# A change to a kernel

A Trainium2 kernel in raw Bass. Each change is traced through the code before it is run; then its result is given, and at the end why.

## The inputs

From the reference program:

~~~python
D_MODEL = 1024
BATCH = 1
SEQ = 256
DEPTH = 2
N_MIXERS = 2
N_META = 16
GDN_HEADS = 8
GDN_HEAD_DIM = 128
GDN_WIDTH = GDN_HEADS * GDN_HEAD_DIM
GDN_CONV = 4
CHUNK = 64
META_PAD = (-N_META) % CHUNK
SC_WIDTH = D_MODEL
SC_CONV = 3
D_FF = 2816
FFN_CONV = 3
N_LAYERS_A = (DEPTH + 1) // 2
N_LAYERS_B = DEPTH // 2
ALPHA = (2.0 * DEPTH) ** 0.25
BETA_INIT = (8.0 * DEPTH) ** -0.25
LN_EPS = 1e-5
RMS_EPS = 1e-6
L2_EPS = 1e-6
Q_BLOCK = 128
P_DIM = 256
MLA_HEADS = 8
MLA_NOPE = 64
MLA_ROPE = 32
MLA_V = 64
Q_LORA = 256
KV_LORA = 256
ROPE_BASE = 10000.0
SB_HEADS = 8
SB_DIM = 64
FOX_HEADS = 16
FOX_DIM = 64
D_FF_2 = ((-(-8 * D_MODEL // 3)) + 255) // 256 * 256
DEEPNORM_ALPHA = (2.0 * DEPTH) ** 0.25
DEEPNORM_BETA = (8.0 * DEPTH) ** -0.25
N_EVEN = (DEPTH + 1) // 2
N_ODD = DEPTH // 2
IN_A = Q_LORA + KV_LORA + MLA_ROPE
IN_B = 3 * SB_HEADS * SB_DIM
IN_C = 3 * FOX_HEADS * FOX_DIM + FOX_HEADS
MIX_A = MLA_HEADS * MLA_V + SB_HEADS * SB_DIM
def setup_inputs(seed=0):
    out = dict(first_inputs(seed))
    for name, value in second_inputs(seed + 1).items():
        if name != "x":
            out[name + "_2"] = value
    return out
def setup_inputs(seed=0):
    import zlib
    import numpy as np
    out = dict(_drawn_inputs(seed))
    spreads = {}
    factors = {'a_norm': 8.0, 'a_q_norm_2': 8.0, 'a_kv_norm_2': 8.0, 'ple_b_gate_2': 8.0}
    for name, (base, spread) in spreads.items():
        noise = np.random.default_rng([zlib.crc32(name.encode()), seed]).standard_normal(out[name].shape)
        drawn = base * np.exp(spread * noise) if base else spread * noise
        out[name] = __import__('jax').numpy.asarray(drawn.astype(out[name].dtype))
    for name, factor in factors.items():
        out[name] = (out[name] * factor).astype(out[name].dtype)
    return out
~~~

## The kernel

This version passes the check below. Parts that the changes do not touch are left out, as marked.

~~~python
from contextlib import ExitStack
import numpy as np
import concourse.bass as bass
from concourse import mybir
F32 = mybir.dt.float32
F32R = mybir.dt.float32r
ALU = mybir.AluOpType
ACT = mybir.ActivationFunctionType
AX = mybir.AxisListType.X
P = 128
D = 1024
KT = D // P
SEQ, META = 256, 16
L = SEQ + META
FF = 2816
FT = FF // P
HEADS_A = 8
CH = 64
# ... lines 19 to 23 left out
RING = 4
# ... lines 25 to 30 left out
U = {}
NU = 0
for _n, _c in _SIZES:
    U[_n] = NU
# ... lines 35 to 41 left out
    PC[_n] = NPC
    NPC += _c
# ... lines 44 to 50 stand in the diff
        at[name] = n
        n += c
    return at, n
CA, NCA = _columns(_CONST_A)
CB, NCB = _columns(_CONST_B)
NEG = -1.0e30
DOWN_ORDER = [4, 5, 6, 7, 0, 1, 2, 3]
def build(nc, w, h0, par, ca, cb, pin, out):
    with ExitStack() as ctx:
        sems = {}
        def S(name):
            if name not in sems:
                sems[name] = ctx.enter_context(nc.semaphore(name))
            return sems[name]
        def sb(name, shape, dt=F32, where=ctx):
            return where.enter_context(nc.sbuf_tensor(name, shape, dt))
# ... lines 67 to 80 left out
        bank = [ctx.enter_context(nc.psum_tensor(f"bank{i}", [P, 512], F32)) for i in range(8)]
        acc, misc = bank[:4], bank[4:]
        def C(name, rows=slice(0, P), n=None):
            n = dict(_CONST_A)[name] if n is None else n
            return con[rows, CA[name]:CA[name] + n]
# ... lines 86 to 96 left out
        with ExitStack() as gdn:
# ... lines 98 to 101 left out
            X = sb("X", [P, NPAIR, HEADS_A, CH], where=gdn)
# ... lines 103 to 109 left out
            eg_last = sb("eg_last", [P, NCH, 8], where=gdn)
# ... lines 111 to 113 left out
        av = sb("av", [P, 2, N_MIX])
        con_b = sb("con_b", [P, NCB])
# ... lines 116 to 125 stand in the diff
            a_lo = sb("a_lo", [P, FT, N_FFN0], F32R, where=ffn)
        with ExitStack() as ple:
            pp = sb("pp", [P, KT, SEQ], where=ple)
        with ExitStack() as att:
            c_hi = sb("c_hi", [P, 4, SEQ], F32R, where=att)
            c_lo = sb("c_lo", [P, 4, SEQ], F32R, where=att)
# ... lines 132 to 147 stand in the diff
        block = ctx.enter_context(nc.Block())
        def halves(t):
            return [slice(0, 64)] if t == 0 else [slice(0, 64), slice(64, 128)]
        def rows_of(t):
            return slice(0, 64) if t == 0 else slice(0, P)
        PAIR_AT = [0, CH, 3 * CH]
        def proj_out(gate, j):
            pair = (acc[(gate + 2) % RING], acc[(gate + 3) % RING]) if j == 0 else (misc[2], misc[3])
# ... lines 156 to 165 left out
        def _(sp):
# ... lines 167 to 180 left out
            for m in range(KT):
                sp.wait_ge(S("ple_h"), KT + m + 1)
# ... lines 183 to 196 left out
        def at(t, j, cols=slice(None)):
            return t[:, j, cols] if isinstance(j, int) else t[:, bass.ds(j, 1), cols].rearrange("p a n -> p (a n)")
        @block.tensor
        def _(pe):
# ... lines 201 to 284 left out
            for t in range(NPAIR):
# ... lines 286 to 295 left out
                for hd in range(HEADS_A):
                    for n, rows in enumerate(halves(t)):
                        cols = slice(PAIR_AT[t] + 64 * n, PAIR_AT[t] + 64 * n + 64)
# ... lines 299 to 304 left out
                cols = slice(PAIR_AT[t], PAIR_AT[t] + P)
# ... lines 306 to 360 left out
            for c in range(NCH):
                t, rows, cols = chunk_of(c)
# ... lines 363 to 368 left out
            for c in range(NCH):
                t, rows, cols = chunk_of(c)
# ... lines 371 to 411 left out
            def tokens(u0, tiles, xh, xl, banks):
                n = tiles // 2
                for j in range(n):
# ... lines 415 to 417 left out
                    for i in range(2):
                        for kk in range(2):
                            k = 2 * j + kk
                            wc = slice(kk * 512, kk * 512 + 512)
                            tk = slice(i * P, i * P + P)
# ... lines 423 to 443 left out
            pe.wait_ge(S("acc_used"), U["m_sbv"])
            tokens(U["m_sbv"], KT, x_hi, x_lo, acc)
            pe.wait_ge(S("c_ready"), 4)
            pe.wait_ge(S("acc_used"), U["m_uq"])
# ... lines 448 to 453 left out
            def scores_mla(hd):
                o = misc[hd % 2]
                kq = (k_m[0:96, hd, :], q_m[0:96, hd, :])
                pe.matmul(o[:, 0:128], kq[1][:, 0:P], kq[0][:, 0:P], start=True, stop=True)
# ... lines 458 to 474 stand in the diff
                    pe.wait_ge(S("sm_probs"), g + 1)
                    if g >= 2:
                        pe.wait_ge(S("sm_turned_copied"), g - 1)
                    o = misc[2 + hd % 2]
                    for j in range(3):
                        mm = pe.transpose(o[:, j * P:j * P + P], prob[:, g % 2, j * P:j * P + P], C("ident"))
                    mm.then_inc(S("sm_turned"), 1)
                def times_v(hd):
                    g = base + hd
                    pe.wait_ge(S("sm_turned_copied"), g + 1)
                    rows = slice(64 * (hd % 2), 64 * (hd % 2) + 64)
                    ob = acc[(hd // 2) % 4]
# ... lines 487 to 494 stand in the diff
                for hd in range(n + 1):
                    if hd + 2 < n:
                        score(hd + 2)
                    if hd < n:
                        turn(hd)
                    if hd >= 1:
                        times_v(hd - 1)
            o_base = [0]
            pe.wait_ge(S("acc_used"), U["m_out"])
            pe.wait_ge(S("con_b_in"), 16)
# ... lines 505 to 553 stand in the diff
                panels(up, 2 * FT, SEQ, True)
                down(dn, SEQ)
                def project(j):
                    if j == 0:
                        pe.wait_ge(S("p_split"), 1)
                        pe.wait_ge(S("acc_used"), proj)
# ... lines 560 to 565 left out
            panels(U["f_qk"], 16, SEQ)
# ... lines 567 to 577 stand in the diff
            panels(U["f_out"], 8, SEQ, True)
# ... lines 579 to 581 left out
        def _(act):
            A = nc.scalar.activation
            def split(u, s):
# ... lines 585 to 590 left out
                A(w_hi[:, slot, :], raw[:, slot, :], ACT.Copy).then_inc(S("hi_ready"), 1)
            def ahead(u, s):
                split(u + RING, s + RING)
            x_sets = [0]
            def layer_norm(n, N):
# ... lines 596 to 600 left out
                A(std[:, 0, 0:N], misc[1][:, 0:N], ACT.Sqrt, bias=eps[:, 0:1], scale=1.0 / D).then_inc(S("ln_std"), 1)
                for k in range(KT):
                    act.wait_ge(S("ln_scaled"), KT * n + k + 1)
                    A(x_hi[:, k, 0:N], r[:, k, 0:N], ACT.Identity, bias=par_col(f"ln_b{n}", k)).then_inc(S("x_hi"), 1)
# ... lines 605 to 610 left out
            for k in range(4):
                act.wait_ge(S(f"h0_in{k // 2}"), 16)
                A(x_hi[:, 2 * k:2 * k + 2, :], h[:, 2 * k:2 * k + 2, :], ACT.Copy).then_inc(S("x_hi"), 1)
# ... lines 614 to 634 left out
            tk = lambda i: tok[:, i, :, :]
# ... lines 636 to 682 left out
            for c in range(NCH):
                t, rows, cols = chunk_of(c)
# ... lines 685 to 715 left out
            def up_phase(u0, N, conv):
                base = ups[0] * FT
                cbase = sum(up_conv[:ups[0]]) * FT
                def pair(u, s, j):
# ... lines 720 to 723 left out
                    if conv is not None:
                        A(cv[:, par, 0:N - 2], acc[g][:, 0:N - 2], ACT.Copy, scale=par_col(conv, j * 3)).then_inc(S("ffn_tap0"), 1)
# ... lines 726 to 735 left out
                    A(at(a_hi, j, slice(0, M)), av[:, par, 0:M], ACT.Copy).then_inc(S("a_hi"), 1)
# ... lines 737 to 745 left out
            def b_tile(u, s, j):
                act.wait_ge(S("unit_done"), u + 1)
                act.wait_ge(S("b_cx"), j)
                A(av[:, 0, 0:N_FFN0], acc[s % RING][:, 0:N_FFN0], ACT.Copy).then_inc(S("b_c"), 1)
# ... lines 750 to 758 left out
            for k in range(4):
                A(x_hi[:, 2 * k:2 * k + 2, 0:N_B], r[:, 2 * k:2 * k + 2, 0:N_B], ACT.Copy).then_inc(S("x_hi"), 1)
            x_hi_n[0] += 4
            out_phase(U["b_out"], 8)
            layer_norm(2, N_B)
# ... lines 764 to 769 stand in the diff
                u = U["m_in"] + j
# ... lines 771 to 774 left out
            for j in range(2):
                act.wait_ge(S("c_sum"), j + 1)
                A(std[:, j, 0:SEQ], misc[j][:, 0:SEQ], ACT.Sqrt, bias=eps[:, 1:2], scale=1.0 / 256).then_inc(S("c_std"), 1)
            for j in range(4):
                act.wait_ge(S("c_normed"), j + 1)
                A(c_hi[:, j, :], r[:, 4 + j, 0:SEQ], ACT.Copy).then_inc(S("c_hi"), 1)
            act.wait_ge(S("acc_used"), U["m_sbqk"])
# ... lines 782 to 789 stand in the diff
                act.wait_ge(S("unit_done"), u + 1)
                ahead(u, u)
            A(v_s[:, 0, :], acc[0][:, :], ACT.Copy).then_inc(S("acc_used"), 2)
            A(v_s[:, 1, :], acc[1][:, :], ACT.Copy).then_inc(S("acc_used"), 2)
            for j in range(2):
                u = U["m_uq"] + j
                act.wait_ge(S("unit_done"), u + 1)
                for m in range(4):
                    A(q_m[0:64, 4 * j + m, :], (acc, misc)[j][m][0:64, 0:SEQ], ACT.Copy).then_inc(S("q_nope"), 1)
# ... lines 799 to 804 left out
            a.then_inc(S("acc_used"), 1)
# ... lines 806 to 809 left out
            A(v_m[:, 1, :], misc[1][:, :], ACT.Copy).then_inc(S("acc_used"), 1)
            ahead(u, u)
            def softmax_heads(n, base, ob):
                for hd in range(n):
                    g = base + hd
                    act.wait_ge(S("sm_max"), g + 1)
# ... lines 816 to 823 stand in the diff
                after(base + n - 1, n - 1, ob)
                o_high(n // 2 - 1, ob, pv(base + n))
            def after(g, hd, ob):
                act.wait_ge(S("sm_turned"), g + 1)
                if g >= 2:
                    act.wait_ge(S("pv_done"), pv(g - 1))
                A(probT[:, g % 2, :], misc[2 + hd % 2][:, 0:384], ACT.Copy).then_inc(S("sm_turned_copied"), 1)
                if hd % 2 and hd >= 3:
                    o_high(hd // 2 - 1, ob, pv(g - 1))
            def pv(g):
                return g if g <= 8 else g + 8
            def o_high(m, ob, pvs):
# ... lines 836 to 873 stand in the diff
                for j in range(2):
                    u = proj + j
                    act.wait_ge(S("unit_done"), u + 1)
                    if i == 1 and j == 0:
                        act.wait_ge(S("ple_h"), KT)
                    for m in range(4):
                        a = A(pp[:, 4 * j + m, :], proj_out(gate, j)[m], ACT.Copy)
                    a.then_inc(S("acc_used"), 1)
                    ahead(u, u)
                for m in range(KT):
                    u = gate + m
                    act.wait_ge(S("unit_done"), u + 1)
                    if m >= 2:
                        act.wait_ge(S("ple_h"), KT * i + m - 1)
                    A(sl[:, m % 2, 0:SEQ], acc[u % RING][:, 0:SEQ], ACT.Sigmoid, bias=par_col(f"ple_b{i}", m)).then_inc(S("acc_used"), 1)
                    ahead(u, u)
            ffn_and_ple(0, 5, U["up2"], U["down2"], U["proj0"], U["gate0"])
            act.wait_ge(S("ple_h"), KT)
            act.wait_ge(S("unit_done"), U["gate0"] + 8)
            for k in range(4):
                A(x_hi[:, 2 * k:2 * k + 2, 0:SEQ], h[:, 2 * k:2 * k + 2, 0:SEQ], ACT.Copy).then_inc(S("x_hi"), 1)
# ... lines 895 to 897 left out
            A(fl[0:16, 0, :], acc[u % RING][0:16, 0:SEQ], ACT.Identity, bias=prm[0:16, PC["b_f"]:PC["b_f"] + 1]).then_inc(S("acc_used"), 1)
            ahead(u, u)
# ... lines 900 to 907 stand in the diff
            act.wait_ge(S("f_act"), 1)
            A(fl[0:16, 1, :], fl[0:16, 1, :], ACT.Exp, scale=-1.0).then_inc(S("f_act"), 1)
# ... lines 910 to 923 stand in the diff
            layer_norm(6, SEQ)
            ffn_and_ple(1, 7, U["up3"], U["down3"], U["proj1"], U["gate1"])
        @block.vector
        def _(dve):
# ... lines 928 to 930 left out
            def split(u, s):
# ... lines 932 to 935 left out
                V.tensor_tensor(w_lo[:, slot, :], raw[:, slot, :], w_hi[:, slot, :].bitcast(F32), ALU.subtract).then_inc(S("lo_ready"), 1)
            def ahead(u, s):
                split(u + RING, s + RING)
# ... lines 939 to 944 left out
            def layer_norm(n, N):
                dve.wait_ge(S("ln_sum"), n + 1)
                mean = misc[0][:, 0:N].unsqueeze(1).to_broadcast([P, 2, N])
                for j in range(4):
                    t = r[:, 2 * j:2 * j + 2, 0:N]
                    V.scalar_tensor_tensor(out=t, in0=mean, scalar=-1.0 / D, in1=t, op0=ALU.mult, op1=ALU.add).then_inc(S("ln_centred"), 1)
# ... lines 951 to 953 left out
                for k in range(KT + 1):
# ... lines 955 to 957 left out
                    if k >= 1:
# ... lines 959 to 961 left out
                        V.scalar_tensor_tensor(out=x_lo[:, m, 0:N], in0=r[:, m, 0:N], scalar=par_col(f"ln_b{n}", m), in1=x_hi[:, m, 0:N].bitcast(F32), op0=ALU.add, op1=ALU.subtract).then_inc(S("x_ready"), 1)
# ... lines 963 to 974 left out
            dve.sem_inc(S("acc_used"), 1)
# ... lines 976 to 985 left out
                dve.sem_inc(S("acc_used"), 1)
# ... lines 987 to 989 left out
            tk = lambda i: tok[:, i, :, :]
# ... lines 991 to 1062 left out
            for lv in range(6):
                for t in range(NPAIR):
# ... lines 1065 to 1068 left out
                    mask = con[pr, CA["levels"] + lv * CH:CA["levels"] + lv * CH + CH].unsqueeze(1).to_broadcast([pr.stop, HEADS_A, CH])
# ... lines 1070 to 1110 left out
            for c in range(NCH):
                t, rows, cols = chunk_of(c)
# ... lines 1113 to 1116 left out
            for c in range(NCH):
                t, rows, cols = chunk_of(c)
# ... lines 1119 to 1166 left out
            def up_phase(u0, N, conv):
                base = ups[0] * FT
                cbase = sum(up_conv[:ups[0]]) * FT
                def pair(u, s, j):
# ... lines 1171 to 1185 left out
                    dve.sem_inc(S("acc_used"), 2)
# ... lines 1187 to 1212 left out
                dve.sem_inc(S("acc_used"), 3)
# ... lines 1214 to 1224 left out
            V.tensor_tensor(p_lo[:, :, :, :], p_raw[:, :, :, :], p_hi[:, :, :, :].bitcast(F32), ALU.subtract).then_inc(S("p_split"), 1)
            rope_rows, swap_rows = slice(64, 96), slice(96, 128)
            ropes = [0]
            def rope(dst, ps):
                n = ropes[0]
                a, b = rope_t[rope_rows, 0, :], rope_t[rope_rows, 1, :]
                V.tensor_tensor(a, ps[swap_rows, 0:SEQ], CBv("rope", swap_rows), ALU.mult)
                V.tensor_tensor(b, ps[rope_rows, 0:SEQ], CBv("rope", rope_rows), ALU.mult).then_inc(S("rope_parts"), 1)
# ... lines 1233 to 1235 left out
            dve.wait_ge(S("con_b_in"), 16)
            for j in range(5):
                u = U["m_in"] + j
                dve.wait_ge(S("unit_done"), u + 1)
                if j < 4:
                    dve.wait_ge(S("c_sq"), j + 1)
                    V.tensor_copy(r[:, j, 0:SEQ], acc[u % RING][:, 0:SEQ]).then_inc(S("acc_used"), 1)
                else:
                    rope(rope_t[rope_rows, 0, :], acc[u % RING]).then_inc(S("acc_used"), 1)
                    dve.wait_ge(S("acc_used"), u + 1)
                    V.tensor_copy(k_m[rope_rows, :, :], rope_t[rope_rows, 0, :].unsqueeze(1).to_broadcast([32, 8, SEQ])).then_inc(S("k_rope"), 1)
# ... lines 1247 to 1253 left out
                    V.scalar_tensor_tensor(out=r[:, 4 + 2 * j + m, 0:SEQ], in0=r[:, 2 * j + m, 0:SEQ], scalar=par_col("q_norm" if j == 0 else "kv_norm", m), in1=sd, op0=ALU.mult, op1=ALU.mult).then_inc(S("c_normed"), 1)
            for j in range(4):
# ... lines 1256 to 1263 stand in the diff
                for m in range(4):
                    a = rope(q_m[rope_rows, 4 * j + m, :], (acc, misc)[j][m])
# ... lines 1266 to 1268 left out
                dve.sem_inc(S("acc_used"), 1)
                dve.sem_inc(S("uq_read"), 1)
                ahead(u, u)
            ahead(U["m_ukn"], U["m_ukn"])
# ... lines 1273 to 1279 stand in the diff
                    if hd < n:
# ... lines 1281 to 1297 stand in the diff
                        V.reciprocal(stat[:, pb, 1, :], stat[:, pb, 1, :]).then_inc(S("sm_recip"), 1)
                        dve.wait_ge(S("sm_recip"), g + 1)
                        V.tensor_scalar(prob[:, pb, 0:128], prob[:, pb, 0:128], stat[:, pb, 1, 0:1], None, ALU.mult)
                        V.tensor_scalar(prob[:, pb, 128:384], prob[:, pb, 128:384], stat[:, pb, 1, 1:2], None, ALU.mult).then_inc(S("sm_probs"), 1)
                    if hd >= 5 and hd % 2 == 1:
                        o_low((hd - 5) // 2, ob)
                for m in (n // 2 - 2, n // 2 - 1):
                    o_low(m, ob)
            def o_low(m, ob):
# ... lines 1307 to 1331 stand in the diff
            residual(U["m_out"], SEQ, 0)
            layer_norm(4, SEQ)
            def ffn_and_ple(i, n, up, dn, proj, gate):
                up_phase(up, SEQ, None)
                down_phase(dn, SEQ, 0)
# ... lines 1337 to 1339 left out
                for m in range(KT):
                    u = gate + m
                    dve.wait_ge(S("acc_used"), u + 1)
                    g = sl[:, m % 2, 0:SEQ]
                    link(V.tensor_tensor(g, g, pp[:, m, :], ALU.mult))
                    V.tensor_tensor(h[:, m, 0:SEQ], h[:, m, 0:SEQ], g, ALU.add).then_inc(S("ple_h"), 1)
                    ahead(u, u)
                dve.wait_ge(S("ple_h"), KT * (i + 1))
            ffn_and_ple(0, 5, U["up2"], U["down2"], U["proj0"], U["gate0"])
# ... lines 1349 to 1355 stand in the diff
            link(V.tensor_tensor_scan(fl[0:16, 3, :], fl[0:16, 0, :], fl[0:16, 2, :], 0.0, ALU.mult, ALU.add))
# ... lines 1357 to 1364 stand in the diff
            layer_norm(6, SEQ)
            ffn_and_ple(1, 7, U["up3"], U["down3"], U["proj1"], U["gate1"])
        @block.gpsimd
        def _(pool):
            pool.sem_inc(S("a_ready"), 2)
            def layer_norm(n, N):
                for k in range(KT):
                    pool.wait_ge(S("ln_scaled"), KT * n + k + 1)
                    nc.gpsimd.tensor_scalar(h[:, k, 0:N], r[:, k, 0:N], par_col(f"ln_b{n}", k), None, ALU.add).then_inc(S("ln_h"), 1)
            def low_parts(n, N):
                with pool.Fori(0, FT // 2) as i:
                    for b in range(2):
                        j = i * 2 + b
                        pool.wait_ge(S("a_hi"), j + (n * FT + 1))
                        nc.gpsimd.tensor_tensor(at(a_lo, j, slice(0, N)), av[:, b, 0:N],
                                                at(a_hi, j, slice(0, N)).bitcast(F32), ALU.subtract).then_inc(S("a_ready"), 1)
            layer_norm(0, N_MIX)
            low_parts(0, N_FFN0)
            layer_norm(1, N_FFN0)
# ... lines 1384 to 1393 stand in the diff
    a = np.zeros((P, NCA), np.float32)
    def put(into, cols, name, value):
        into[:, cols[name]:cols[name] + value.shape[1]] = value
    full = np.arange(P)[None, :]
# ... lines 1398 to 1422 left out
    inv = (1.0 / (np.float32(10000.0) ** (np.arange(0, dim, 2, dtype=np.float32) / np.float32(dim)))).astype(np.float32)
    ang = np.arange(SEQ, dtype=np.float32)[None, :] * inv[:, None]
    cos, sin = np.cos(ang).astype(np.float32), np.sin(ang).astype(np.float32)
    rope = np.zeros((P, SEQ), np.float32)
# ... lines 1427 to 1436 stand in the diff
    def panel(u, m):
        t = np.zeros((D, P), np.float32)
        t[:, :m.shape[1]] = m
        w[u] = t.reshape(KT, P, P).transpose(1, 0, 2).reshape(P, D)
# ... lines 1441 to 1470 left out
    rope = np.zeros((D, P), np.float32)
# ... lines 1472 to 1493 left out
def _parameters(v):
    par = np.zeros((P, NPC), np.float32)
    def put(name, a):
        t = a.reshape(-1, P, a.shape[1]).transpose(1, 0, 2).reshape(P, -1)
        par[:, PC[name]:PC[name] + t.shape[1]] = t
# ... lines 1499 to 1537 left out
~~~

## The check

Each version is built for the chip and then run in the instruction-level simulator with its race detector on. The run must end, and the outputs must be finite and agree with the reference within bounds. A version can fail by a data race, a semaphore race, a deadlock, NaN or inf, wrong values, a read of memory that it has not written, or a refusal by the build. The simulator fills memory that was never written with NaN and refuses most reads of bytes that still belong to an earlier tile.

## Change 1, to the kernel above

~~~diff
--- before.py
+++ after.py
@@ -44,7 +44,7 @@
 _CONST_A = [("ident", P), ("ones", P), ("half_ones", P), ("half_tri", P), ("tri64", CH), ("eye64", CH), ("incl", CH),
             ("levels", 6 * CH), ("pair_up", CH), ("one_col", 31), ("live0", 1)]
 _CONST_B = [("mla_mask", 384), ("fox_mask", 384), ("sb_mask", 384), ("sb_past", 384), ("neg_tri", P), ("neg_ones", P),
-            ("rope", SEQ), ("sel", 16 * P)]
+            ("rope", SEQ), ("sel", 16)]
 def _columns(names):
     at, n = {}, 0
     for name, c in names:
@@ -116,10 +116,11 @@
         p_raw = sb("p_raw", [P, 2, 2, SEQ])
         p_hi = sb("p_hi", [P, 2, 2, SEQ], F32R)
         p_lo = sb("p_lo", [P, 2, 2, SEQ], F32R)
-        smx = sb("smx", [P, 2, 384])
+        smx = sb("smx", [P, 4, 384])
         prob = sb("prob", [P, 2, 384])
         probT = sb("probT", [P, 2, 384])
-        sb_log = sb("sb_log", [P, 2, 384])
+        sel_r = sb("sel_r", [P, 16 * P], F32R)
+        mask_r = sb("mask_r", [P, 2, P], F32R)
         stat = sb("stat", [P, 2, 3, 2])
         with ExitStack() as ffn:
             a_hi = sb("a_hi", [P, FT, N_FFN0], F32R, where=ffn)
@@ -132,16 +133,18 @@
             q_m = sb("q_m", [P, 8, SEQ], where=att)
             k_m = sb("k_m", [P, 8, SEQ], where=att)
             v_m = sb("v_m", [P, 2, 512], where=att)
-            q_s = sb("q_s", [P, 4, SEQ], where=att)
-            k_s = sb("k_s", [P, 4, SEQ], where=att)
+            k_s = sb("k_s", [P, 8, SEQ], F32R, where=att)
+            q_s = sb("q_s", [P, 8, SEQ], F32R, where=att)
+            q_sl = sb("q_sl", [P, 8, SEQ], F32R, where=att)
             v_s = sb("v_s", [P, 2, 512], where=att)
             rope_t = sb("rope_t", [P, 2, SEQ], where=att)
         with ExitStack() as fox:
-            q_f = sb("q_f", [P, 8, SEQ], where=fox)
-            k_f = sb("k_f", [P, 8, SEQ], where=fox)
+            q_f = sb("q_f", [P, 16, SEQ], F32R, where=fox)
+            k_f = sb("k_f", [P, 16, SEQ], F32R, where=fox)
+            k_fl = sb("k_fl", [P, 16, SEQ], F32R, where=fox)
             v_f = sb("v_f", [P, 2, 2, 512], where=fox)
-            fl = sb("fl", [P, 5, SEQ], where=fox)
-            dcum_col = sb("dcum_col", [P, 2, 16], where=fox)
+            dn = sb("dn", [P, SEQ], F32R, where=fox)
+        fl = r[:, 0:5, 0:SEQ]
         up_conv = [1, 1, 0, 0]
         def CBv(name, rows=slice(0, P)):
             return con_b[rows, CB[name]:CB[name] + dict(_CONST_B)[name]]
@@ -458,17 +461,17 @@
                 return pe.matmul(o[:, 128:384], kq[1][:, P:SEQ], kq[0][:, 0:SEQ], start=True, stop=True)
             def scores_fox(hd):
                 o = misc[hd % 2]
-                rows = slice(64 * (hd % 2), 64 * (hd % 2) + 64)
-                k, q = k_f[rows, hd // 2, :], q_f[rows, hd // 2, :]
-                sel = con_b[0:16, CB["sel"] + hd * P:CB["sel"] + hd * P + P]
-                pe.matmul(o[:, 0:128], q[:, 0:P], k[:, 0:P], start=True, stop=False)
-                pe.matmul(o[:, 0:128], sel, fl[0:16, 4, 0:P], start=False, stop=True)
-                pe.matmul(o[:, 128:384], q[:, P:SEQ], k[:, 0:SEQ], start=True, stop=False)
-                return pe.matmul(o[:, 128:384], sel, fl[0:16, 4, 0:SEQ], start=False, stop=True)
+                q, k, kl = q_f[:, hd, :], k_f[:, hd, :], k_fl[:, hd, :]
+                sel = sel_r[:, hd * P:hd * P + P]
+                for tk, cols, n in ((slice(0, P), slice(0, 128), P), (slice(P, SEQ), slice(128, 384), SEQ)):
+                    pe.matmul(o[:, cols], q[:, tk], k[:, 0:n], start=True, stop=False)
+                    pe.matmul(o[:, cols], q[:, tk], kl[:, 0:n], start=False, stop=False)
+                    mm = pe.matmul(o[:, cols], sel, dn[:, 0:n], start=False, stop=True)
+                return mm
             def softmax_heads(n, base, scores, v):
                 def score(hd):
                     if base + hd >= 2:
-                        pe.wait_ge(S("sm_masked"), base + hd - 1)
+                        pe.wait_ge(S("sm_max"), base + hd - 1)
                     scores(hd).then_inc(S("sm_scores"), 1)
                 def turn(hd):
                     g = base + hd
@@ -487,8 +490,7 @@
                     if hd % 2 == 0 and hd >= 8:
                         pe.wait_ge(S("o_split"), o_base[0] + hd // 2 - 3)
                     pT = probT[:, g % 2, :]
-                    pe.matmul(ob[rows, 0:128], v(0, hd), pT[:, 0:128], start=True, stop=True)
-                    pe.matmul(ob[rows, 128:256], v(0, hd), pT[:, 128:256], start=True, stop=False)
+                    pe.matmul(ob[rows, 0:256], v(0, hd), pT[:, 0:256], start=True, stop=False)
                     pe.matmul(ob[rows, 128:256], v(1, hd), pT[:, 256:384], start=False, stop=True).then_inc(S("pv_done"), 1)
                 score(0)
                 score(1)
@@ -505,49 +507,46 @@
             pe.wait_ge(S("m_ready"), 1)
             softmax_heads(8, 0, scores_mla, lambda i, hd: v_m[:, i, hd * 64:hd * 64 + 64])
             o_base[0] = 4
-            def sb_ops(hd):
-                rows = slice(64 * (hd % 2), 64 * (hd % 2) + 64)
-                return k_s[rows, hd // 2, :], q_s[rows, hd // 2, :]
             def sb_z(hd):
-                k, q = sb_ops(hd)
-                if hd >= 2:
-                    pe.wait_ge(S("sb_rem"), hd - 1)
-                else:
-                    pe.wait_ge(S("sm_masked"), 8)
-                o = misc[hd % 2]
-                pe.matmul(o[:, 0:256], k[:, 0:P], q[:, 0:SEQ], start=True, stop=True)
-                pe.matmul(o[:, 256:384], k[:, P:SEQ], q[:, P:SEQ], start=True, stop=True).then_inc(S("sb_logits"), 1)
-            def sb_sums(hd):
-                k, q = sb_ops(hd)
-                rem = prob[:, hd % 2, :]
-                pe.wait_ge(S("sb_rem"), hd + 1)
-                if hd >= 2:
-                    pe.wait_ge(S("sb_min"), hd - 1)
+                if hd >= 4:
+                    pe.wait_ge(S("sb_att"), hd - 3)
+                elif hd < 2:
+                    pe.wait_ge(S("sm_max"), 8)
                 else:
                     pe.wait_ge(S("sm_turned_copied"), 8)
-                o = misc[2 + hd % 2]
+                o = misc[hd]if hd < 4 else misc[hd - 4]
+                k, q, ql = k_s[:, hd, :], q_s[:, hd, :], q_sl[:, hd, :]
                 pe.matmul(o[:, 0:256], k[:, 0:P], q[:, 0:SEQ], start=True, stop=False)
-                pe.matmul(o[:, 0:256], CBv("neg_tri"), rem[:, 0:256], start=False, stop=False)
-                pe.matmul(o[:, 128:256], CBv("neg_ones"), rem[:, 256:384], start=False, stop=True)
-                pe.matmul(o[:, 256:384], k[:, P:SEQ], q[:, P:SEQ], start=True, stop=False)
-                pe.matmul(o[:, 256:384], CBv("neg_tri"), rem[:, 256:384], start=False, stop=True).then_inc(S("sb_sum"), 1)
-            sb_z(0)
-            sb_z(1)
-            for pair in range(4):
-                heads = (2 * pair, 2 * pair + 1)
-                for hd in heads:
+                pe.matmul(o[:, 0:256], k[:, 0:P], ql[:, 0:SEQ], start=False, stop=False)
+                pe.matmul(o[:, 0:128], mask_r[:, 1, :], mask_r[:, 0, :], start=False, stop=False)
+                pe.matmul(o[:, 256:384], k[:, P:SEQ], q[:, P:SEQ], start=False, stop=False)
+                pe.matmul(o[:, 256:384], k[:, P:SEQ], ql[:, P:SEQ], start=False, stop=False)
+                pe.matmul(o[:, 256:384], mask_r[:, 1, :], mask_r[:, 0, :], start=False, stop=True).then_inc(S("sb_logits"), 1)
+            def sb_sums(hd):
+                pe.wait_ge(S("sb_rem"), hd + 1)
+                o, rem = misc[hd % 4], prob[:, hd % 2, :]
+                pe.matmul(o[:, 0:256], CBv("neg_tri"), rem[:, 0:256], start=False, stop=False, skip_group_check=True)
+                pe.matmul(o[:, 128:256], CBv("neg_ones"), rem[:, 256:384], start=False, stop=False, skip_group_check=True)
+                pe.matmul(o[:, 256:384], CBv("neg_tri"), rem[:, 256:384], start=False, stop=True, skip_group_check=True).then_inc(S("sb_sum"), 1)
+            def sb_times_v(hd):
+                pe.wait_ge(S("sb_att"), hd + 1)
+                rows = slice(64 * (hd % 2), 64 * (hd % 2) + 64)
+                ob = acc[hd // 2]
+                if hd % 2 == 0:
+                    pe.wait_ge(S("o_split"), hd // 2 + 1)
+                weights = probT[:, hd % 2, :]
+                pe.matmul(ob[rows, 0:256], v_s[:, 0, hd * 64:hd * 64 + 64], weights[:, 0:256], start=True, stop=False)
+                pe.matmul(ob[rows, 128:256], v_s[:, 1, hd * 64:hd * 64 + 64], weights[:, 256:384], start=False, stop=True).then_inc(S("pv_done"), 1)
+            pe.wait_ge(S("mask_set"), 1)
+            for hd in range(3):
+                sb_z(hd)
+            for hd in range(9):
+                if hd < 8:
                     sb_sums(hd)
-                    if hd + 2 < 8:
-                        sb_z(hd + 2)
-                for hd in heads:
-                    pe.wait_ge(S("sb_att"), hd + 1)
-                    rows = slice(64 * (hd % 2), 64 * (hd % 2) + 64)
-                    ob = acc[pair]
-                    if hd % 2 == 0:
-                        pe.wait_ge(S("o_split"), pair + 1)
-                    weights = probT[:, hd % 2, :]
-                    pe.matmul(ob[rows, 0:256], v_s[:, 0, hd * 64:hd * 64 + 64], weights[:, 0:256], start=True, stop=False)
-                    pe.matmul(ob[rows, 128:256], v_s[:, 1, hd * 64:hd * 64 + 64], weights[:, 256:384], start=False, stop=True).then_inc(S("pv_done"), 1)
+                if hd >= 1:
+                    sb_times_v(hd - 1)
+                if hd + 3 < 8:
+                    sb_z(hd + 3)
             panels(U["m_out"], 8, SEQ, True)
             layer_norm(4, U["m_out"], SEQ, False)
             def ffn_and_ple(i, n, up, dn, proj, gate):
@@ -567,11 +566,8 @@
             for g in range(2):
                 pe.wait_ge(S("acc_used"), U["f_v"] + 4 * g)
                 tokens(U["f_v"] + 4 * g, KT, x_hi, x_lo, acc)
-            pe.wait_ge(S("dcum"), 1)
-            for i in range(2):
-                mm = pe.transpose(misc[0][:, i * 16:i * 16 + 16], fl[0:16, 3, i * P:i * P + P], C("ident", slice(0, 16), 16))
-            mm.then_inc(S("dcum_turned"), 1)
-            pe.wait_ge(S("dcum_copied"), 1)
+            pe.wait_ge(S("dn_ready"), 1)
+            pe.wait_ge(S("sel_set"), 1)
             pe.wait_ge(S("acc_used"), U["f_out"])
             o_base[0] = 8
             softmax_heads(16, 8, scores_fox, lambda i, hd: v_f[:, i, hd // 8, (hd % 8) * 64:(hd % 8) * 64 + 64])
@@ -764,6 +760,9 @@
             up_phase(U["up1"], N_B, "f_conv1")
             down_phase(U["down1"])
             layer_norm(3, SEQ)
+            act.wait_ge(S("con_b_in"), 16)
+            A(mask_r[:, 0, :], CBv("sb_mask")[:, 0:P], ACT.Copy)
+            A(mask_r[:, 1, :], C("ident"), ACT.Copy).then_inc(S("mask_set"), 1)
             act.wait_ge(S("p_in"), 16)
             A(p_hi[:, :, :, :], p_raw[:, :, :, :], ACT.Copy).then_inc(S("p_hi"), 1)
             for j in range(5):
@@ -782,8 +781,15 @@
             for j in range(8):
                 u = U["m_sbqk"] + j
                 act.wait_ge(S("unit_done"), u + 1)
-                dst = (q_s if j < 4 else k_s)[:, j % 4, :]
-                A(dst, acc[u % RING][:, 0:SEQ], ACT.Copy, scale=0.125 if j < 4 else 1.0).then_inc(S("acc_used"), 1)
+                o, g = acc[u % RING], 2 * (j % 4)
+                if j < 4:
+                    A(q_s[0:64, g, :], o[0:64, 0:SEQ], ACT.Copy, scale=0.125)
+                    A(q_s[64:128, g + 1, :], o[64:128, 0:SEQ], ACT.Copy, scale=0.125).then_inc(S("s_hi"), 1)
+                    A(q_s[64:128, g, :], o[0:64, 0:SEQ], ACT.Copy, scale=0.125)
+                    A(q_s[0:64, g + 1, :], o[64:128, 0:SEQ], ACT.Copy, scale=0.125).then_inc(S("s_read"), 1)
+                else:
+                    A(k_s[0:64, g, :], o[0:64, 0:SEQ], ACT.Copy)
+                    A(k_s[64:128, g + 1, :], o[64:128, 0:SEQ], ACT.Copy).then_inc(S("s_hi"), 1)
                 ahead(u, u)
             for j in range(4):
                 u = U["m_sbv"] + j
@@ -816,8 +822,8 @@
                     if g >= 2:
                         act.wait_ge(S("sm_turned"), g - 1)
                     pb = g % 2
-                    A(prob[:, pb, 0:128], smx[:, pb, 0:128], ACT.Exp, bias=stat[:, pb, 0, 0:1], accum_out=stat[:, pb, 1, 0:1])
-                    A(prob[:, pb, 128:384], smx[:, pb, 128:384], ACT.Exp, bias=stat[:, pb, 0, 1:2],
+                    A(prob[:, pb, 0:128], smx[:, pb, 0:128], ACT.Exp, bias=stat[:, pb, 0, 0:1], scale=-1.0, accum_out=stat[:, pb, 1, 0:1])
+                    A(prob[:, pb, 128:384], smx[:, pb, 128:384], ACT.Exp, bias=stat[:, pb, 0, 1:2], scale=-1.0,
                       accum_out=stat[:, pb, 1, 1:2]).then_inc(S("sm_exp"), 1)
                     if hd >= 1:
                         after(g - 1, hd - 1, ob)
@@ -836,38 +842,37 @@
                 act.wait_ge(S("pv_done"), pvs)
                 A(x_hi[:, ob + m, 0:SEQ], acc[m % 4][:, 0:SEQ], ACT.Copy).then_inc(S("x_hi"), 1)
             softmax_heads(8, 0, 0)
-            def sb_exp(hd):
-                pb = hd % 2
+            act.preload_act_table_set("natural_log_exp_and_others")
+            def sb_soft(hd):
+                z = smx[:, hd % 4, :]
                 act.wait_ge(S("sb_logits"), hd + 1)
-                A(smx[:, pb, :], misc[pb][:, 0:384], ACT.Abs).then_inc(S("sb_abs"), 1)
+                if hd >= 4:
+                    act.wait_ge(S("sb_rem"), hd - 3)
+                A(z, misc[hd % 4][:, 0:384], ACT.Abs).then_inc(S("sb_abs"), 1)
                 act.wait_ge(S("sb_abs"), hd + 1)
-                A(smx[:, pb, :], smx[:, pb, :], ACT.Exp, scale=-1.0).then_inc(S("sb_exp"), 1)
-            def sb_ln(hd):
+                A(z, z, ACT.Exp, scale=-1.0).then_inc(S("sb_exp"), 1)
                 act.wait_ge(S("sb_exp"), hd + 1)
-                A(smx[:, hd % 2, :], smx[:, hd % 2, :], ACT.Ln, bias=1.0).then_inc(S("sb_ln"), 1)
+                A(z, z, ACT.Ln, bias=1.0).then_inc(S("sb_ln"), 1)
             def sb_att(hd):
-                act.wait_ge(S("sb_min"), hd + 1)
+                act.wait_ge(S("sb_sum"), hd + 1)
                 if hd >= 2:
                     act.wait_ge(S("pv_done"), 8 + hd - 1)
-                A(probT[:, hd % 2, :], sb_log[:, hd % 2, :], ACT.Exp).then_inc(S("sb_att"), 1)
-            sb_exp(0)
-            sb_exp(1)
-            for pair in range(4):
-                heads = (2 * pair, 2 * pair + 1)
-                for hd in heads:
-                    sb_ln(hd)
-                if pair:
-                    o_high(pair - 1, 4, 8 + 2 * pair)
-                if pair < 3:
-                    for hd in heads:
-                        sb_exp(hd + 2)
-                for hd in heads:
-                    sb_att(hd)
+                A(probT[:, hd % 2, :], misc[hd % 4][:, 0:384], ACT.Exp).then_inc(S("sb_att"), 1)
+            sb_soft(0)
+            sb_soft(1)
+            for hd in range(8):
+                if hd + 2 < 8:
+                    sb_soft(hd + 2)
+                sb_att(hd)
+                if hd % 2 and hd >= 3:
+                    o_high(hd // 2 - 1, 4, 8 + hd - 1)
             o_high(3, 4, 16)
             x_hi_n[0] += 8
             out_phase(U["m_out"], 8)
             layer_norm(4, SEQ)
             def ffn_and_ple(i, n, up, dn, proj, gate):
+                if i == 0:
+                    A(sel_r[:, :].rearrange("p (a n) -> p a n", a=16), CBv("sel").unsqueeze(2).to_broadcast([P, 16, P]), ACT.Copy).then_inc(S("sel_set"), 1)
                 up_phase(up, SEQ, None)
                 down_phase(dn)
                 layer_norm(n, SEQ)
@@ -900,8 +905,15 @@
             for j in range(16):
                 u = U["f_qk"] + j
                 act.wait_ge(S("unit_done"), u + 1)
-                dst = (q_f if j < 8 else k_f)[:, j % 8, :]
-                A(dst, acc[u % RING][:, 0:SEQ], ACT.Copy, scale=0.125 if j < 8 else 1.0).then_inc(S("acc_used"), 1)
+                o, g = acc[u % RING], 2 * (j % 8)
+                if j < 8:
+                    A(q_f[0:64, g, :], o[0:64, 0:SEQ], ACT.Copy, scale=0.125)
+                    A(q_f[64:128, g + 1, :], o[64:128, 0:SEQ], ACT.Copy, scale=0.125).then_inc(S("f_hi"), 1)
+                else:
+                    A(k_f[0:64, g, :], o[0:64, 0:SEQ], ACT.Copy)
+                    A(k_f[64:128, g + 1, :], o[64:128, 0:SEQ], ACT.Copy).then_inc(S("f_hi"), 1)
+                    A(k_f[64:128, g, :], o[0:64, 0:SEQ], ACT.Copy)
+                    A(k_f[0:64, g + 1, :], o[64:128, 0:SEQ], ACT.Copy).then_inc(S("f_read"), 1)
                 ahead(u, u)
             act.wait_ge(S("acc_used"), U["f_f"] + 1)
             A(fl[0:16, 1, :], fl[0:16, 0, :], ACT.Abs).then_inc(S("f_act"), 1)
@@ -910,14 +922,16 @@
             act.wait_ge(S("f_act"), 2)
             A(fl[0:16, 1, :], fl[0:16, 1, :], ACT.Ln, bias=1.0).then_inc(S("f_act"), 1)
             for g in range(2):
+                if g == 1:
+                    act.wait_ge(S("dcum"), 1)
+                    act.wait_ge(S("fox_zero"), 1)
+                    A(dn[0:16, :], fl[0:16, 4, :], ACT.Copy).then_inc(S("dn_hi"), 1)
                 for j in range(4):
                     u = U["f_v"] + 4 * g + j
                     act.wait_ge(S("unit_done"), u + 1)
                     ahead(u, u)
                 A(v_f[:, 0, g, :], acc[0][:, :], ACT.Copy).then_inc(S("acc_used"), 2)
                 A(v_f[:, 1, g, :], acc[1][:, :], ACT.Copy).then_inc(S("acc_used"), 2)
-            act.wait_ge(S("dcum_turned"), 1)
-            A(dcum_col[:, :, :], misc[0][:, 0:32].rearrange("p (a n) -> p a n", a=2), ACT.Copy).then_inc(S("dcum_copied"), 1)
             softmax_heads(16, 8, 0)
             x_hi_n[0] += 8
             out_phase(U["f_out"], 8)
@@ -1256,8 +1270,23 @@
                 dve.wait_ge(S("c_hi"), j + 1)
                 dve.wait_ge(S("c_normed"), j + 1)
                 V.tensor_tensor(c_lo[:, j, :], r[:, 4 + j, 0:SEQ], c_hi[:, j, :].bitcast(F32), ALU.subtract).then_inc(S("c_ready"), 1)
-            for j in range(12):
-                ahead(U["m_sbqk"] + j, U["m_sbqk"] + j)
+            for j in range(8):
+                u = U["m_sbqk"] + j
+                o, g = acc[u % RING], 2 * (j % 4)
+                hi, lo, c = (q_s, q_sl, 0.125) if j < 4 else (k_s, k_s, 1.0)
+                even, odd = (slice(0, 64), slice(64, 128)) if j < 4 else (slice(64, 128), slice(0, 64))
+                dve.wait_ge(S("s_hi"), j + 1)
+                if j == 0:
+                    dve.wait_ge(S("q_sl_zero"), 1)
+                V.scalar_tensor_tensor(out=lo[even, g, :], in0=o[0:64, 0:SEQ], scalar=c, in1=hi[0:64, g, :].bitcast(F32), op0=ALU.mult, op1=ALU.subtract)
+                V.scalar_tensor_tensor(out=lo[odd, g + 1, :], in0=o[64:128, 0:SEQ], scalar=c, in1=hi[64:128, g + 1, :].bitcast(F32), op0=ALU.mult, op1=ALU.subtract).then_inc(S("s_lo"), 1)
+                dve.wait_ge(S("s_lo"), j + 1)
+                if j < 4:
+                    dve.wait_ge(S("s_read"), j + 1)
+                dve.sem_inc(S("acc_used"), 1)
+                ahead(u, u)
+            for j in range(4):
+                ahead(U["m_sbv"] + j, U["m_sbv"] + j)
             for j in range(2):
                 u = U["m_uq"] + j
                 dve.wait_ge(S("unit_done"), u + 1)
@@ -1273,7 +1302,7 @@
             ahead(U["m_ukv"], U["m_ukv"])
             dve.wait_ge(S("k_rope"), 1)
             dve.sem_inc(S("m_ready"), 1)
-            def softmax_heads(n, base, scale, mask, ob, dcum):
+            def softmax_heads(n, base, scale, mask, ob):
                 for hd in range(n + 1):
                     g = base + hd
                     pb = g % 2
@@ -1281,17 +1310,9 @@
                         dve.wait_ge(S("sm_scores"), g + 1)
                         if g >= 2:
                             dve.wait_ge(S("sm_exp"), g - 1)
-                        s = smx[:, pb, :]
-                        if dcum is None:
-                            V.scalar_tensor_tensor(out=s, in0=misc[hd % 2][:, 0:384], scalar=scale, in1=mask, op0=ALU.mult, op1=ALU.add).then_inc(S("sm_masked"), 1)
-                        else:
-                            V.scalar_tensor_tensor(out=s[:, 0:128], in0=misc[hd % 2][:, 0:128], scalar=dcum[:, 0, hd:hd + 1], in1=mask[:, 0:128], op0=ALU.add, op1=ALU.add)
-                            V.scalar_tensor_tensor(out=s[:, 128:384], in0=misc[hd % 2][:, 128:384], scalar=dcum[:, 1, hd:hd + 1], in1=mask[:, 128:384], op0=ALU.add, op1=ALU.add).then_inc(S("sm_masked"), 1)
-                        dve.wait_ge(S("sm_masked"), g + 1)
-                        V.tensor_reduce(stat[:, pb, 2, 0:1], s[:, 0:128], AX, ALU.max)
-                        V.tensor_reduce(stat[:, pb, 2, 1:2], s[:, 128:384], AX, ALU.max).then_inc(S("sm_top"), 1)
-                        dve.wait_ge(S("sm_top"), g + 1)
-                        V.tensor_scalar(stat[:, pb, 0, :], stat[:, pb, 2, :], -1.0, None, ALU.mult).then_inc(S("sm_max"), 1)
+                        for cols, j in ((slice(0, 128), 0), (slice(128, 384), 1)):
+                            v = V.tensor_tensor_reduce(out=smx[:, pb, cols], in0=misc[hd % 2][:, cols], in1=mask[:, cols], scale=-scale, scalar=3.0e38, op0=ALU.add, op1=ALU.min, accum_out=stat[:, pb, 0, j:j + 1])
+                        v.then_inc(S("sm_max"), 1)
                     if hd >= 1:
                         g, pb = g - 1, (g - 1) % 2
                         dve.wait_ge(S("sm_exp"), g + 1)
@@ -1307,25 +1328,14 @@
                 x_hi_n[0] += 1
                 dve.wait_ge(S("x_hi"), x_hi_n[0])
                 V.tensor_tensor(x_lo[:, ob + m, 0:SEQ], acc[m % 4][:, 0:SEQ], x_hi[:, ob + m, 0:SEQ].bitcast(F32), ALU.subtract).then_inc(S("o_split"), 1)
-            softmax_heads(8, 0, 96.0 ** -0.5, CBv("mla_mask"), 0, None)
-            for pair in range(4):
-                for hd in (2 * pair, 2 * pair + 1):
-                    pb = hd % 2
-                    rem = prob[:, pb, :]
-                    dve.wait_ge(S("sb_ln"), hd + 1)
-                    if hd >= 2:
-                        dve.wait_ge(S("sb_sum"), hd - 1)
-                    V.scalar_tensor_tensor(out=rem, in0=misc[pb][:, 0:384], scalar=0.0, in1=smx[:, pb, :], op0=ALU.max, op1=ALU.add).then_inc(S("sb_soft"), 1)
-                    dve.wait_ge(S("sb_soft"), hd + 1)
-                    V.tensor_tensor(rem, rem, CBv("sb_past"), ALU.mult).then_inc(S("sb_rem"), 1)
-                if pair:
-                    o_low(pair - 1, 4)
-                for hd in (2 * pair, 2 * pair + 1):
-                    pb = hd % 2
-                    dve.wait_ge(S("sb_sum"), hd + 1)
-                    if hd >= 2:
-                        dve.wait_ge(S("sb_att"), hd - 1)
-                    V.scalar_tensor_tensor(out=sb_log[:, pb, :], in0=misc[2 + pb][:, 0:384], scalar=0.0, in1=CBv("sb_mask"), op0=ALU.min, op1=ALU.add).then_inc(S("sb_min"), 1)
+            softmax_heads(8, 0, 96.0 ** -0.5, CBv("mla_mask"), 0)
+            for hd in range(8):
+                dve.wait_ge(S("sb_ln"), hd + 1)
+                if hd >= 2:
+                    dve.wait_ge(S("sb_sum"), hd - 1)
+                V.scalar_tensor_tensor(out=prob[:, hd % 2, :], in0=misc[hd % 4][:, 0:384], scalar=0.0, in1=smx[:, hd % 4, :], op0=ALU.max, op1=ALU.add).then_inc(S("sb_rem"), 1)
+                if hd % 2 and hd >= 3:
+                    o_low(hd // 2 - 1, 4)
             o_low(3, 4)
             dve.wait_ge(S("o_split"), 8)
             dve.sem_inc(S("x_ready"), KT)
@@ -1349,7 +1359,20 @@
             x_low(h, SEQ, 2)
             ahead(U["f_f"], U["f_f"])
             for j in range(16):
-                ahead(U["f_qk"] + j, U["f_qk"] + j)
+                u = U["f_qk"] + j
+                o, g = acc[u % RING], 2 * (j % 8)
+                hi, lo, c = (q_f, q_f, 0.125) if j < 8 else (k_f, k_fl, 1.0)
+                even, odd = (slice(64, 128), slice(0, 64)) if j < 8 else (slice(0, 64), slice(64, 128))
+                dve.wait_ge(S("f_hi"), j + 1)
+                if j == 8:
+                    dve.wait_ge(S("fox_zero"), 1)
+                V.scalar_tensor_tensor(out=lo[even, g, :], in0=o[0:64, 0:SEQ], scalar=c, in1=hi[0:64, g, :].bitcast(F32), op0=ALU.mult, op1=ALU.subtract)
+                V.scalar_tensor_tensor(out=lo[odd, g + 1, :], in0=o[64:128, 0:SEQ], scalar=c, in1=hi[64:128, g + 1, :].bitcast(F32), op0=ALU.mult, op1=ALU.subtract).then_inc(S("f_lo"), 1)
+                dve.wait_ge(S("f_lo"), j + 1)
+                if j >= 8:
+                    dve.wait_ge(S("f_read"), j - 7)
+                dve.sem_inc(S("acc_used"), 1)
+                ahead(u, u)
             dve.wait_ge(S("f_act"), 3)
             link(V.scalar_tensor_tensor(out=fl[0:16, 2, :], in0=fl[0:16, 0, :], scalar=0.0, in1=fl[0:16, 1, :], op0=ALU.min, op1=ALU.subtract))
             link(V.memset(fl[0:16, 0, :], 1.0))
@@ -1357,8 +1380,10 @@
             V.tensor_scalar(fl[0:16, 4, :], fl[0:16, 3, :], -1.0, None, ALU.mult).then_inc(S("dcum"), 1)
             for j in range(8):
                 ahead(U["f_v"] + j, U["f_v"] + j)
-            dve.wait_ge(S("dcum_copied"), 1)
-            softmax_heads(16, 8, 1.0, CBv("fox_mask"), 0, dcum_col)
+                if j == 4:
+                    dve.wait_ge(S("dn_hi"), 1)
+                    V.tensor_tensor(dn[32:48, :], fl[0:16, 4, :], dn[0:16, :].bitcast(F32), ALU.subtract).then_inc(S("dn_ready"), 1)
+            softmax_heads(16, 8, 1.0, CBv("fox_mask"), 0)
             dve.wait_ge(S("o_split"), 16)
             dve.sem_inc(S("x_ready"), KT)
             residual(U["f_out"], SEQ, 0)
@@ -1384,10 +1409,15 @@
             layer_norm(2, N_B)
             low_parts(1, N_FFN1)
             layer_norm(3, SEQ)
+            nc.gpsimd.memset(q_sl[:, :, :].bitcast(F32), 0.0).then_inc(S("q_sl_zero"), 1)
             for n in range(2):
                 layer_norm(4 + 2 * n, SEQ)
                 low_parts(2 + n, SEQ)
                 layer_norm(5 + 2 * n, SEQ)
+                if n == 0:
+                    pool.wait_ge(S("ple_h"), KT)
+                    nc.gpsimd.memset(k_fl[:, :, :].bitcast(F32), 0.0)
+                    nc.gpsimd.memset(dn[:, :].bitcast(F32), 0.0).then_inc(S("fox_zero"), 1)
 def _constants():
     p, f = np.arange(P)[:, None], np.arange(CH)[None, :]
     pc = p % CH
@@ -1427,10 +1457,11 @@
     rope[64:96] = np.concatenate([cos, cos])
     rope[96:128] = np.concatenate([-sin, sin])
     put(b, CB, "rope", rope)
-    sel = np.zeros((P, 16, P))
+    sel = np.zeros((P, 16))
     for hd in range(16):
         sel[hd, hd] = 1.0
-    put(b, CB, "sel", sel.reshape(P, 16 * P))
+        sel[32 + hd, hd] = 1.0
+    put(b, CB, "sel", sel)
     return a, b
 def _stream(v):
     w = np.zeros((NU, P, D), np.float32)
~~~

### Trace

1. Hunks in order.
- `sel` shrinks from 16*P columns to 16, so con_b goes from 4096 to 2064 columns.
- `smx` gets 4 slots; `sb_log` is dropped; `sel_r` and `mask_r` (F32R) are added.
- att: `k_s`, `q_s`, `q_sl` become [P,8,SEQ] F32R. fox: `q_f`, `k_f`, `k_fl` become [P,16,SEQ] F32R, `dn` is added, and `fl` becomes a view of `r`.
- PE: `scores_fox` uses hi/lo operands, `score` waits on `sm_max`, `times_v` merges two matmuls, the stick-breaking part is rewritten over misc[0..3], and the dcum transposes go.
- ACT: `mask_r` is filled; split copies with `s_hi`, `s_read`, `f_hi`, `f_read`; `Exp` with scale -1; `sb_soft` and `sb_att`; `sel_r`; `dn`.
- DVE: lo parts with the `acc_used` increments, `tensor_tensor_reduce`, a new sb loop, and `dn[32:48]`.
- Pool: memsets of `q_sl`, `k_fl`, `dn`. Host: `sel` gets rows hd and 32+hd.

2. Space. Persistent bytes per partition: con_b -8128, smx +3072, sb_log -3072, sel_r +8192, mask_r +1024, in sum +1088. The att set is 8192 + 16384 + 4096 + 24576 + 4096 + 2048 = 59392; the fox set is 49152 + 8192 + 1024 = 58368. The lines with the other buffers are left out, so no total can be formed.

3. Do the stick-breaking operands hold the right product? For j=0, `q_s[0:64, 0]` and `q_s[64:128, 0]` both hold q hi. `q_sl[0:64, 0]` holds q lo and the other half is zero. `k_s[0:64, 0]` holds k hi and `k_s[64:128, 0]` holds k lo. Then k·q = khi·qhi + klo·qhi, and k·ql = khi·qlo. For odd head 1, hi sits in 64:128, the q copy in 0:64, and k lo in 0:64: the halves are swapped consistently. Unit j=7 writes heads 6 and 7. Each lo instruction has one PSUM and one SBUF input, which is legal.

4. Are the zero halves written first? `memset(q_sl...)` increments `q_sl_zero`, and DVE waits at j == 0. For fox, `fox_zero` is awaited at j == 8 by DVE and before `dn[0:16]` by ACT. PE reads `q_sl` only after `pe.wait_ge(S("acc_used"), U["m_sbv"])`, behind DVE's increments. The memsets of `q_sl` and `k_fl` overlay ffn space: the first follows Pool's layer_norm(3), which depends on the down product, and the second follows `ple_h` >= KT. Both stand after the last readers of `a_lo`.

5. Units j < 4 of m_sbqk: ACT increments `s_hi` after two copies, then reads the same bank twice more for `s_read`. DVE, released by `s_hi`, reads `o[0:64]` and `o[64:128]` of that same bank. Nothing orders these reads for j < 4, and `f_hi` / `f_read` does likewise for j >= 8. The bytes cannot be corrupted as memory: both are reads, the destinations differ (`q_s` copy halves against `q_sl`), and `acc_used` rises only after `s_lo` and `s_read`. The Trainium skill's PSUM page says that on silicon a ScalarE read together with a VectorE read of one bank and quadrant raises `PSUM_COLLISION`. Whether the check's race detector counts two reads is not shown. This stays open as the chief risk.

6. `acc_used` changes owner for these units. DVE's increments all land before PE passes U["m_sbv"], and ACT's next increments follow `unit_done` of m_sbv. Increments by the two engines therefore do not interleave. In fox, ACT's f_f increment precedes `f_hi`, which precedes DVE's first increment; the wait `U["f_f"] + 1` is met in that order.

7. PSUM group of `sb_z`. The first matmul has start=True on 0:256 and clears the bits of the whole bank in all quadrants. The write to 256:384 with start=False then overwrites, and the `ql` and mask matmuls add. `sb_sums` adds later with `skip_group_check=True`; no start intervenes in that bank, since the next head there is hd+4. The mask matmul contributes sb_mask through an identity. At a masked place z is about -1e30, `Abs` gives 1e30, `Exp` with scale -1 gives 0, `Ln(1)` gives 0, and max(z,0)+0 = 0. That replaces `sb_past` if the two masks agree; their constants are left out. No infinity arises.

8. Run of the sb loop.
- z(0) and z(1) wait for `sm_max` 8; z(2) and z(3) wait for `sm_turned_copied` 8; z(4) waits for `sb_att` 1, z(7) for 4. Each frees misc[hd%4].
- PE hd=1: sums(1), times_v(0) after att(0), z(4) after att(0). ACT hd=2: `sb_soft(4)` needs `sb_logits` 5 and `sb_rem` 1, both reachable.
- DVE hd=3: rem(3), then o_low(0), which needs o_high(0) from ACT hd=3. That needs sum(3), hence rem(3), already issued, and `pv_done` 10 from times_v(1). The chain is free.
- Last: ACT hd=7 takes att(7), then o_high(2) with `pv_done` 14, then o_high(3) with 16. DVE's order of o_low is 0,1,2,3. No cycle.

9. Reuse: `smx[hd%4]` waits `sb_rem` hd-3; `prob[hd%2]` waits `sb_sum` hd-1; `probT[hd%2]` waits `pv_done` 8+hd-1, which is head hd-2. For heads 0 and 1, ACT has already passed `pv_done` 8 and `sm_turned` 8. `acc[hd//2]` waits `o_split` hd//2+1, all four supplied by MLA.

10. Softmax: `tensor_tensor_reduce` with scale -s and min gives smx = -s·(x+mask) and stat = -max; `Exp` of -smx + stat is exp(score - max). The mask now comes before scaling and is still about -1e29. The instruction has one PSUM input. All waits on `sm_masked`, `sm_top`, `sb_min`, `sb_soft` are gone with their increments.

11. Fox: q hi+lo against k hi in both halves, plus q hi against `k_fl`, gives three terms. `sel_r` picks dn[hd] + dn[32+hd], which is -dcum of the key; the query term is constant along a row and cancels in the softmax. `dn_ready` and `sel_set` are awaited. DVE's wait for `dn_hi` at j == 4 follows splits that ACT reaches after `dn_hi`; ACT waits only for `dcum`, which stands earlier on DVE. No cycle.

12. `fl` inside `r`: ACT first writes it after `ple_h` KT, behind layer_norm(5)'s readers of `r`, and `residual(U["f_out"]...)` comes after the attention has consumed `dn`. The parameter `dn` of `ffn_and_ple` shadows the buffer only locally.

13. Forecast: data flow, counts and reuse close. The riskiest new access is the lo pass over a bank that ACT still reads; its release is closed by `dve.wait_ge(S("s_read"), j + 1)` before `sem_inc`. What remains is a read/read bank conflict, if the detector counts it, then space and the unseen rules for the new instructions. A pass is the likelier result.

Verdict before the run: it passes the check (chance of passing: 62 in 100).

### Result

The version failed with a data race.

~~~text
PsumBankConflict: PSUM bank conflict (core 0): DVE READ(bank2) and the earlier Activation READ(bank2) both use PSUM bank 2, partitions 0-31, and nothing orders them: the earlier instruction is Activation instruction #584 and engine DVE is only synchronized with Activation instructions through #583.
Prior Instruction I-8114 : ACT Activation out=[dt.float32r@q_s_set+131072:[[2048, 64], [1, 256]]] in=[dt.float32@bank2_set:[[512, 64], [1, 256]], 0, 0.125, 0] func=ActivationFunctionType.Copy 
Current Instruction I-10769 : DVE TensorScalarPtr wait:S[q_sl_zero]>=1 out=[dt.float32r@q_sl_set:[[2048, 64], [1, 256]]] in=[dt.float32@bank2_set:[[512, 64], [1, 256]], 0.125, dt.float32@q_s_set:[[2048, 64], [1, 256]]] op0=AluOpType.mult reverse0=False op1=AluOpType.subtract reverse1=False apply_transpose=False is_tensor_scalar_addr=False is_scalar_tensor_tensor=True is_tensor_tensor_scan=False negate_second_output=False 
~~~

## Trying a fix

Step 5 found it. ACT #584 is the first copy after `s_hi`, writing `q_s` at partition 64 from bank2; DVE's `q_sl` pass knows ACT only through #583. The `s_read` wait stands after the DVE reads; `f_read` repeats the slip. Both waits belong before them.

~~~diff
--- before.py
+++ after.py
@@ -1277,4 +1277,6 @@
                 even, odd = (slice(0, 64), slice(64, 128)) if j < 4 else (slice(64, 128), slice(0, 64))
                 dve.wait_ge(S("s_hi"), j + 1)
+                if j < 4:
+                    dve.wait_ge(S("s_read"), j + 1)
                 if j == 0:
                     dve.wait_ge(S("q_sl_zero"), 1)
@@ -1282,6 +1284,4 @@
                 V.scalar_tensor_tensor(out=lo[odd, g + 1, :], in0=o[64:128, 0:SEQ], scalar=c, in1=hi[64:128, g + 1, :].bitcast(F32), op0=ALU.mult, op1=ALU.subtract).then_inc(S("s_lo"), 1)
                 dve.wait_ge(S("s_lo"), j + 1)
-                if j < 4:
-                    dve.wait_ge(S("s_read"), j + 1)
                 dve.sem_inc(S("acc_used"), 1)
                 ahead(u, u)
@@ -1365,4 +1365,6 @@
                 even, odd = (slice(64, 128), slice(0, 64)) if j < 8 else (slice(0, 64), slice(64, 128))
                 dve.wait_ge(S("f_hi"), j + 1)
+                if j >= 8:
+                    dve.wait_ge(S("f_read"), j - 7)
                 if j == 8:
                     dve.wait_ge(S("fox_zero"), 1)
@@ -1370,6 +1372,4 @@
                 V.scalar_tensor_tensor(out=lo[odd, g + 1, :], in0=o[64:128, 0:SEQ], scalar=c, in1=hi[64:128, g + 1, :].bitcast(F32), op0=ALU.mult, op1=ALU.subtract).then_inc(S("f_lo"), 1)
                 dve.wait_ge(S("f_lo"), j + 1)
-                if j >= 8:
-                    dve.wait_ge(S("f_read"), j - 7)
                 dve.sem_inc(S("acc_used"), 1)
                 ahead(u, u)
~~~

With both waits first, all four ACT reads of a unit's bank finish before DVE opens it, in `m_sbqk` and in `f_qk`. ACT reaches `s_read` and `f_read` without waiting for that unit's DVE pass, so no cycle arises, and no count or byte changes. What may still show is a fault hidden behind this stop: the stick-breaking loop, `tensor_tensor_reduce`, the masks or numerical bounds. A pass is likelier than not. Chance of passing: 70 in 100.

The patched version passed the check.

The pass confirms that DVE's low pass now starts after ACT's last read of the bank; it says nothing of a chip, where the patched version was not run. The patch cures the fault. "all four ACT reads" holds for `j < 4` and for fox `j >= 8`; other units have two. The fox hunk was not tested alone. The waits inside `split` and `panels` are left out, so "no cycle arises" rests on the run and not on the printed code alone.

## Why change 1 failed

The message and the Trainium skill's PSUM page give the rule: two engines may not use one bank and quadrant unordered, two reads included. Before the change, each unit of `m_sbqk` and `f_qk` had one reader: a single ACT copy carried the `acc_used` increment, and DVE only ran `ahead`. On a chip, by that page, overlapping ScalarE and VectorE reads raise `PSUM_COLLISION` and mostly return wrong data; overlap is likely here.

The trace in hindsight. Step 5 found the pair and left it open. Its sentence "The bytes cannot be corrupted as memory: both are reads" misses the harm which the PSUM page gives: colliding readers mostly get wrong data, and read against read is listed. The step cited the error from that page and left out the data.

Step 13 then named `dve.wait_ge(S("s_read"), j + 1)` before `sem_inc` as what closes the bank's release, which is true. But that line protects the next matmul's write to the bank, not the two DVE reads printed above it; the patched version needed only that wait and its `f_read` twin moved up.

The step also left the outcome to whether the detector counts two reads, though the order was already known to be missing. The printed order of `s_hi`, the two later copies and the DVE reads, with the page's rule, was reason enough to forecast a failure.

Step 11's "ACT waits only for `dcum`" leaves out the printed `act.wait_ge(S("fox_zero"), 1)`; Pool raises that semaphore after its wait for `ple_h`, so it adds no cycle.

The byte sums in step 2 and the loop counts in step 8 recount correctly.

To carry over. When two engines use the same PSUM bank in the same 32-partition quadrant, check that every pair of their accesses there is ordered, one way or the other, even where both are reads. A semaphore raised midway through the first engine's copies does not order the copies after it, and a wait placed only before the bank is released does not order the second engine's reads above it.
